# A change to a kernel

A Trainium2 kernel in Tile. Each change is traced through the code before it is run; then its result is given, and at the end why.

## The reference

~~~python
import jax, jax.numpy as jnp
from jax import lax
import numpy as np
D_MODEL = 1024
BATCH = 1
SEQ = 1024
DEPTH = 1
D_MIX = D_MODEL
D_POOL = D_MIX // 2
D_LRU = D_MIX - D_POOL
POOL_WINDOWS = (2, 4, 8, 16)
N_POOL_GROUPS = len(POOL_WINDOWS)
POOL_GROUP_WIDTH = D_POOL // N_POOL_GROUPS
LRU_HEADS = 8
LRU_BLOCK = D_LRU // LRU_HEADS
CONV_WIDTH = 4
LRU_C = 8.0
D_FF = 4 * D_MODEL
PLE_DIM = 256
RMS_EPS = 1e-6
D_IN_PROJ = D_POOL + D_LRU + D_LRU
kernel_name = "hybrid_pool_rglru_block"
def rms_norm(x, g):
    xf = x.astype(jnp.float32)
    y = xf * lax.rsqrt(jnp.mean(xf * xf, axis=-1, keepdims=True) + RMS_EPS)
    return (y * g.astype(jnp.float32)).astype(x.dtype)
def multiscale_pool_mixer(u, pool_w, pool_b, pool_scale):
    B, S, _ = u.shape
    ug = u.reshape(B, S, N_POOL_GROUPS, POOL_GROUP_WIDTH).astype(jnp.float32)
    csum = jnp.cumsum(ug, axis=1)
    t = jnp.arange(S)
    outs = []
    for g, w in enumerate(POOL_WINDOWS):
        c = csum[:, :, g]
        c_lag = jnp.pad(c, ((0, 0), (w, 0), (0, 0)))[:, :S]
        count = jnp.minimum(t + 1, w).astype(jnp.float32)
        outs.append((c - c_lag) / count[None, :, None] - ug[:, :, g])
    d = jnp.stack(outs, axis=2).astype(u.dtype)
    y = jnp.einsum('bsgc,gcd->bsgd', d, pool_w) + pool_b
    return y.reshape(B, S, D_POOL) * pool_scale
def causal_depthwise_conv(u, w, b):
    S = u.shape[1]
    upad = jnp.pad(u, ((0, 0), (CONV_WIDTH - 1, 0), (0, 0)))
    y = b
    for k in range(CONV_WIDTH):
        y = y + upad[:, k:k + S] * w[k]
    return y
def _linear_recurrence_combine(c1, c2):
    a1, b1 = c1
    a2, b2 = c2
    return a1 * a2, a2 * b1 + b2
def rg_lru(u, gate_a_w, gate_a_b, gate_x_w, gate_x_b, lru_L):
    B, S, W = u.shape
    uh = u.reshape(B, S, LRU_HEADS, LRU_BLOCK)
    r = jax.nn.sigmoid(jnp.einsum('bshi,hij->bshj', uh, gate_a_w) + gate_a_b).reshape(B, S, W)
    i = jax.nn.sigmoid(jnp.einsum('bshi,hij->bshj', uh, gate_x_w) + gate_x_b).reshape(B, S, W)
    log_a = LRU_C * r.astype(jnp.float32) * jax.nn.log_sigmoid(lru_L.astype(jnp.float32))
    a = jnp.exp(log_a)
    mult = jnp.sqrt(-jnp.expm1(2.0 * log_a))
    is_first = (jnp.arange(S) == 0)[None, :, None]
    mult = jnp.where(is_first, 1.0, mult)
    b = mult * (i * u).astype(jnp.float32)
    _, h = lax.associative_scan(_linear_recurrence_combine, (a, b), axis=1)
    return h.astype(u.dtype)
def setup_inputs(seed: int = 0) -> dict:
    key = jax.random.key(seed)
    ks = jax.random.split(key, 24)
    f32 = jnp.float32
    nrm = lambda k, shape, scale: jax.random.normal(k, shape, f32) * scale
    gain = lambda k, shape: 1.0 + 0.05 * jax.random.normal(k, shape, f32)
    L = DEPTH
    rad = jnp.sqrt(jax.random.uniform(ks[12], (L, D_LRU), f32, 0.9 ** 2, 0.999 ** 2))
    lru_L = jnp.log(rad) - jnp.log1p(-rad)
    return {
        "x": jax.random.normal(ks[0], (BATCH, SEQ, D_MODEL), f32),
        "p": jax.random.normal(ks[1], (DEPTH, BATCH, SEQ, PLE_DIM), f32),
        "norm_mix_g": gain(ks[2], (L, D_MODEL)),
        "w_in": nrm(ks[3], (L, D_MODEL, D_IN_PROJ), D_MODEL ** -0.5),
        "pool_w": nrm(ks[4], (L, N_POOL_GROUPS, POOL_GROUP_WIDTH, POOL_GROUP_WIDTH), POOL_GROUP_WIDTH ** -0.5),
        "pool_b": nrm(ks[5], (L, N_POOL_GROUPS, POOL_GROUP_WIDTH), 0.01),
        "pool_scale": gain(ks[6], (L, D_POOL)),
        "conv_w": nrm(ks[7], (L, CONV_WIDTH, D_LRU), CONV_WIDTH ** -0.5),
        "conv_b": nrm(ks[8], (L, D_LRU), 0.01),
        "gate_a_w": nrm(ks[9], (L, LRU_HEADS, LRU_BLOCK, LRU_BLOCK), LRU_BLOCK ** -0.5),
        "gate_a_b": nrm(ks[10], (L, LRU_HEADS, LRU_BLOCK), 0.01),
        "gate_x_w": nrm(ks[11], (L, LRU_HEADS, LRU_BLOCK, LRU_BLOCK), LRU_BLOCK ** -0.5),
        "gate_x_b": nrm(ks[13], (L, LRU_HEADS, LRU_BLOCK), 0.01),
        "lru_L": lru_L,
        "w_out": nrm(ks[14], (L, D_MIX, D_MODEL), D_MIX ** -0.5),
        "norm_mlp_g": gain(ks[15], (L, D_MODEL)),
        "w_up": nrm(ks[16], (L, D_MODEL, D_FF), D_MODEL ** -0.5),
        "w_down": nrm(ks[17], (L, D_FF, D_MODEL), D_FF ** -0.5),
        "norm_ple_g": gain(ks[18], (L, D_MODEL)),
        "w_ple_gate": nrm(ks[19], (L, D_MODEL, D_MODEL), D_MODEL ** -0.5),
        "b_ple_gate": nrm(ks[20], (L, D_MODEL), 0.01),
        "w_ple_proj": nrm(ks[21], (L, PLE_DIM, D_MODEL), PLE_DIM ** -0.5),
        "norm_final_g": gain(ks[22], (D_MODEL,)),
    }
def reference(x, p, norm_mix_g, w_in, pool_w, pool_b, pool_scale, conv_w, conv_b,
              gate_a_w, gate_a_b, gate_x_w, gate_x_b, lru_L, w_out, norm_mlp_g,
              w_up, w_down, norm_ple_g, w_ple_gate, b_ple_gate, w_ple_proj, norm_final_g):
    h = x
    for l in range(DEPTH):
        z = rms_norm(h, norm_mix_g[l])
        proj = z @ w_in[l]
        u_pool = proj[..., :D_POOL]
        u_lru = proj[..., D_POOL:D_POOL + D_LRU]
        u_gate = proj[..., D_POOL + D_LRU:]
        y_pool = multiscale_pool_mixer(u_pool, pool_w[l], pool_b[l], pool_scale[l])
        xb = causal_depthwise_conv(u_lru, conv_w[l], conv_b[l])
        y_lru = rg_lru(xb, gate_a_w[l], gate_a_b[l], gate_x_w[l], gate_x_b[l], lru_L[l])
        y_lru = y_lru * jax.nn.gelu(u_gate)
        h = h + jnp.concatenate([y_pool, y_lru], axis=-1) @ w_out[l]
        z = rms_norm(h, norm_mlp_g[l])
        h = h + jnp.square(jax.nn.relu(z @ w_up[l])) @ w_down[l]
        z = rms_norm(h, norm_ple_g[l])
        gate = jax.nn.sigmoid(z @ w_ple_gate[l] + b_ple_gate[l])
        h = h + gate * (p[l] @ w_ple_proj[l])
    return rms_norm(h, norm_final_g)
_drawn_inputs = setup_inputs
def setup_inputs(seed=0):
    import zlib
    import numpy as np
    out = dict(_drawn_inputs(seed))
    spreads = {}
    factors = {'pool_b': 8.0,
     'conv_b': 6.399,
     'gate_a_b': 64.0,
     'gate_x_b': 64.0,
     'norm_ple_g': 23.814,
     'b_ple_gate': 200.0}
    for name, (base, spread) in spreads.items():
        noise = np.random.default_rng([zlib.crc32(name.encode()), seed]).standard_normal(out[name].shape)
        drawn = base * np.exp(spread * noise) if base else spread * noise
        out[name] = __import__('jax').numpy.asarray(drawn.astype(out[name].dtype))
    for name, factor in factors.items():
        out[name] = (out[name] * factor).astype(out[name].dtype)
    return out
~~~

## The kernel

This version passes the check below. Parts that the changes do not touch are left out, as marked.

~~~python
from contextlib import ExitStack
import concourse.bass as bass
import concourse.tile as tile
from concourse import mybir
from concourse._compat import with_exitstack
F32 = mybir.dt.float32
F32R = mybir.dt.float32r
AF = mybir.ActivationFunctionType
ALU = mybir.AluOpType
P = 128
S = 1024
D = 1024
DFF = 4096
HALF = 512
EPS = 1e-6
WARM = 17
LATER = ((), (0, 1), (2, 3), (4, 5), (6, 7), (), ())
LAST_POOL = (3, 6)
GROUPS = (slice(0, 512), slice(512, 768), slice(768, 1024))
NT = D // P
ORDER = ((0, 1, 2, 3, 4, 5, 6, 7), (2, 3, 4, 5, 6, 7, 0, 1), (0, 1, 4, 5, 6, 7, 2, 3))
FETCH = ((0, 1, 2, 3), (0, 1), (2, 3))
NLRU = 4
# ... lines 24 to 32 stand in the diff
for _name, _w in (
    ("g_mix", 8), ("g_mlp", 8), ("g_ple", 8), ("g_fin", 8), ("pool_b", 4), ("pool_s", 4),
    ("conv_w", 16), ("conv_b", 4), ("ga_b", 4), ("gx_b", 4), ("lru_l", 4), ("b_ple", 8),
):
    COLS[_name] = _n
    _n += _w
NVEC = _n
@with_exitstack
def block_kernel(
    ctx: ExitStack,
    tc: tile.TileContext,
    xT: bass.AP,
    pT: bass.AP,
    vec: bass.AP,
    w_lru: bass.AP,
    w_in: bass.AP,
    pool_w: bass.AP,
    gates: bass.AP,
    w_out: bass.AP,
    w_up: bass.AP,
    w_down: bass.AP,
    w_gate: bass.AP,
    w_proj: bass.AP,
    outT: bass.AP,
):
    nc = tc.nc
    pool = ctx.enter_context(tc.tile_pool(name="pool", bufs=1))
    wp = ctx.enter_context(tc.tile_pool(name="wp", bufs=2))
    pp = ctx.enter_context(tc.tile_pool(name="pp", bufs=2, space=bass.MemoryType.PSUM))
    pd = ctx.enter_context(tc.tile_pool(name="pd", bufs=4, space=bass.MemoryType.PSUM))
    def fixed(name, dt):
        return pool.tile([P, S], dt, name=name)
    h_all = pool.tile([P, NT, S], F32, name="h")
# ... lines 66 to 80 stand in the diff
        if one or len(turn) % 2 == 1:
            return [(slice(0, S), banks(name))]
        return [(hs, bank(f"{name}_{hs.start}")) for hs in HALVES]
    def f32(ap):
        return ap.bitcast(F32)
    def col(name, i):
        c = COLS[name] + i
        return vecs[:, c : c + 1]
    def split(src, hi, lo, g=None, eng=None):
        if g is None:
            nc.scalar.activation(hi, src, AF.Copy)
            (eng or nc.vector).tensor_tensor(lo, src, f32(hi), ALU.subtract)
# ... lines 93 to 145 stand in the diff
    def small_weights(name, raw):
        hi, lo = HL[:, 2], HL[:, 3]
        split(raw, hi, lo)
        return hi, lo
    def mm(parts, whi, wlo, zhi, zlo, first, last):
        outs = [
            (slice(hs.start + n, hs.start + min(n + HALF, w)), ps[:, n : min(n + HALF, w)])
            for hs, ps in parts
            for w in (hs.stop - hs.start,)
            for n in range(0, w, HALF)
        ]
        for w, z in ((whi, zhi), (whi, zlo), (wlo, zhi)):
            for hs, ps in outs:
                nc.tensor.matmul(
                    ps, w, z[:, hs],
                    start=first and z is zhi and w is whi,
                    stop=last and w is wlo,
                )
    def kblk(t, k):
        return t[:, k * P : (k + 1) * P]
# ... lines 166 to 172 left out
    nc.scalar.activation(eps, ones_f[:, :1], AF.Copy, scale=EPS)
# ... lines 174 to 177 left out
    class Norm:
        def __init__(self, name, acc, tmp, eng=None):
            self.name, self.acc, self.tmp = name, acc, tmp
            self.eng = eng or nc.vector
            self.n = {}
        def add(self, t, hs=slice(0, S)):
            n = self.n.get(hs.start, 0)
            if n == 0:
                nc.scalar.activation(self.acc[:, hs], t[:, hs], AF.Square)
            else:
                sq = self.tmp[n % len(self.tmp)][:, hs]
                nc.scalar.activation(sq, t[:, hs], AF.Square)
                self.eng.tensor_tensor(self.acc[:, hs], self.acc[:, hs], sq, ALU.add)
            self.n[hs.start] = n + 1
        def sums(self, halves=HALVES):
            parts = []
            for hs in halves:
                n = hs.stop - hs.start
                j = (hs.start // HALF) % 2
                hi, lo = HL[:, 2 * j, :n], HL[:, 2 * j + 1, :n]
                o = bank(f"{self.name}_ps{hs.start}")[:, :n]
                nc.vector.tensor_copy(hi, self.acc[:, hs])
                nc.vector.tensor_tensor(lo, self.acc[:, hs], f32(hi), ALU.subtract)
                nc.tensor.matmul(o, ones, hi, start=True, stop=False)
                nc.tensor.matmul(o, ones, lo, start=False, stop=True)
                parts.append((hs, o))
            return parts
        def sums_of(self, hs, squares):
            o = bank(f"{self.name}_ps{hs.start}")[:, : hs.stop - hs.start]
            for n, sq in enumerate(squares):
                nc.tensor.matmul(o, ones_f, sq, start=n == 0, stop=n == len(squares) - 1)
            return [(hs, o)]
        def rstd(self, out, parts=None):
            for hs, o in parts or self.sums():
                nc.scalar.activation(out[:, hs], o, AF.Sqrt, bias=eps, scale=1.0 / D)
                nc.vector.reciprocal(out[:, hs], out[:, hs])
    norm = Norm("n0", T[0], T[1:3], nc.gpsimd)
    ps_l = [psum(f"ps_l{o}") for o in range(3)]
    for _ in range(WARM):
        nc.tensor.matmul(ps_l[2][0][1][:, :P], ones, ones, start=True, stop=True)
    for k in range(NT):
        for hs in HALVES if k == 0 else (slice(0, S),):
            nc.sync.dma_start(H[k][:, hs], xT[k * P : (k + 1) * P, hs])
            split(H[k][:, hs], A[k][0][:, hs], A[k][1][:, hs], col("g_mix", k))
            if hs.start == 0:
                if k == 0:
                    ask()
                elif k == 1:
                    ask()
                whi, wlo = weights() if k else asked.pop(0)
        norm.add(H[k])
        if k == NT - 1:
            norm.rstd(R)
        for o in range(3):
            mm(ps_l[o], kblk(whi, o), kblk(wlo, o), *A[k], k == 0, k == NT - 1)
    nc.gpsimd.memset(T[5], 0.0)
    rv = T[5].rearrange("p (n a t c) -> p n a t c", n=2, a=2, t=2)
    for pair in range(2):
        for a in range(2):
            for par in range(2):
                r = slice(64 * par, 64 * par + 64)
                nc.sync.dma_start(rv[r, pair, a, :, r], gates[pair, a, par])
# ... lines 240 to 242 left out
    neg, e, s, s2, poly, cpos, cneg = (sp[:, i] for i in range(7))
    nc.vector.tensor_scalar_mul(neg, lv, -1.0)
    nc.vector.tensor_tensor(e, lv, neg, ALU.max)
    nc.scalar.activation(e, e, AF.Exp, scale=-1.0)
    nc.vector.tensor_scalar_add(s, e, 2.0)
    nc.vector.reciprocal(s, s)
    nc.vector.tensor_tensor(s, s, e, ALU.mult)
# ... lines 250 to 258 left out
    def project(i):
        whi, wlo = weights()
        ps = psum(f"ps_i{i}")
        for k in range(NT):
            mm(ps, kblk(whi, k), kblk(wlo, k), *A[k], k == 0, k == NT - 1)
        return ps
    def normed(dst, parts):
        for hs, ps in parts:
            nc.vector.tensor_tensor(dst[:, hs], ps, R[:, hs], ALU.mult)
    def conv(o, ps):
        u, xb = (H[6], T[4])[o % 2], H[o]
        normed(u, ps)
        nc.scalar.activation(
            xb, u, AF.Identity, bias=col("conv_b", o), scale=col("conv_w", 4 * o + TAPS - 1)
        )
        for j in range(1, TAPS):
            nc.vector.scalar_tensor_tensor(
                xb[:, j:], u[:, : S - j], col("conv_w", 4 * o + TAPS - 1 - j), xb[:, j:],
                ALU.mult, ALU.add,
            )
        split(xb, *B[4 + o])
    LSETS = ((H[4], H[5], H[6]), (H[7], T[3], T[4]))
    gate_w, mix_w = {}, {}
    def ask_gates(pair):
        gate_w[pair] = small_weights(f"gw{pair}", T[5][:, pair * HALF : (pair + 1) * HALF])
    def ask_mix():
        raw = wp.tile([P, S], F32, tag="raw", name="pw_raw")[:, :HALF]
        nc.sync.dma_start(raw, pool_w)
        mix_w[0] = small_weights("pw", raw)
    def lru_gates(pair):
        hi, lo = gate_w[pair]
        for t in range(2):
            o = 2 * pair + t
            ct, rt, _ = LSETS[t]
            for a, (dst, b) in enumerate(((rt, "ga_b"), (ct, "gx_b"))):
                ps = psum(f"ps_g{a}{o}")
                mm(ps, kblk(hi, 2 * a + t), kblk(lo, 2 * a + t), *B[4 + o], True, True)
                for hs, part in ps:
                    nc.scalar.activation(dst[:, hs], part, AF.Sigmoid, bias=col(b, o))
            nc.gpsimd.tensor_tensor(H[o], H[o], ct, ALU.mult)
    def lru_scan(pair):
        for t in range(2):
            o = 2 * pair + t
            a, r, m = LSETS[t]
            nc.scalar.activation(a, r, AF.Exp, scale=cneg[:, o : o + 1])
            nc.scalar.activation(r, r, AF.Tanh, scale=cpos[:, o : o + 1])
            nc.scalar.activation(m, a, AF.Square)
            nc.vector.scalar_tensor_tensor(m, m, 1.0, r, ALU.add, ALU.mult)
        for t in range(2):
            o = 2 * pair + t
# ... lines 309 to 311 left out
            nc.vector.tensor_tensor(m, m, H[o], ALU.mult)
            nc.vector.tensor_tensor_scan(H[o], a, m, 0.0, ALU.mult, ALU.add)
    def gate_out(o, ps):
        g = (T[0], T[1], T[5])[o % 3]
        normed(g, ps)
        nc.scalar.activation(g, g, AF.Gelu_apprx_tanh)
        nc.vector.tensor_tensor(g, g, H[o], ALU.mult)
        split(g, *B[4 + o])
    def pool_windows(g, ps):
        w = WINDOWS[g]
        u, *st = T[:3]
        normed(u, ps)
        cur, step, n = u, 1, 0
        while step < w:
            nxt = st[n % 2]
            nc.gpsimd.tensor_tensor(nxt[:, step:], cur[:, step:], cur[:, : S - step], ALU.add)
            nc.vector.tensor_copy(nxt[:, :step], cur[:, :step])
            cur, step, n = nxt, 2 * step, n + 1
        nc.vector.tensor_tensor(cur[:, : w - 1], cur[:, : w - 1], recip_t[:, : w - 1], ALU.mult)
        nc.vector.tensor_tensor(cur[:, : w - 1], cur[:, : w - 1], u[:, : w - 1], ALU.subtract)
        nc.vector.scalar_tensor_tensor(
            cur[:, w - 1 :], cur[:, w - 1 :], 1.0 / w, u[:, w - 1 :], ALU.mult, ALU.subtract
        )
        split(cur, *B[g])
    def pool_mix(pair):
        whi, wlo = mix_w[0]
        for t in range(2):
            g = 2 * pair + t
            ps = psum(f"ps_p{g}")
            mm(ps, kblk(whi, g), kblk(wlo, g), *B[g], True, True)
            for hs, part in ps:
                nc.vector.tensor_scalar(
                    T[5][:, hs], part, col("pool_b", g), col("pool_s", g), ALU.add, ALU.mult
                )
            split(T[5], *B[g])
# ... lines 347 to 352 left out
    lru_gates(0)
    ask_gates(1)
    pool_windows(1, project(2))
    lru_scan(0)
    ps = project(3)
    lru_gates(1)
    ask_mix()
    pool_windows(2, ps)
    ps = project(4)
    pool_mix(0)
    pool_windows(3, ps)
    gate_out(0, project(5))
    lru_scan(1)
    gate_out(1, project(6))
# ... lines 367 to 373 stand in the diff
        ps = psum(f"ps_o{o}")
        for k in range(NT):
# ... lines 376 to 478 stand in the diff
            nc.sync.dma_start(rp, pT[k * P : (k + 1) * P, :])
            split(rp, *B[k])
# ... lines 481 to 486 stand in the diff
            ps = banks(f"ps_e{g}_{o}")
            pair = ps[:, :HALF], ps[:, HALF:]
        else:
            pair = bank(f"ps_e{g}_{o}"), bank(f"ps_j{g}_{o}")
        return [x[:, : hs.stop - hs.start] for x in pair]
    def ple_gate(g, hs, o, pg):
        if o in FETCH[g]:
# ... lines 494 to 500 stand in the diff
    def ple_out(hs, o, pg, pj, add=True, last=False):
        t = T[3 + o % 2][:, : hs.stop - hs.start]
        hv = H[o][:, hs]
        nc.vector.tensor_tensor(t, pg, R[:, hs], ALU.mult)
        nc.scalar.activation(t, t, AF.Sigmoid, bias=col("b_ple", o))
        if last:
            nc.scalar.activation(root, t[:, :1], AF.Sqrt)
        e = T[3 + (o + last) % 2][:, : hs.stop - hs.start]
        nc.vector.tensor_tensor(e, t, pj, ALU.mult)
        nc.vector.tensor_tensor(hv, hv, e, ALU.add)
        if add:
            fin.add(H[o], hs)
    out_v = outT.rearrange("(o p) s -> p o s", p=P)
    def store(os, hs):
        nc.sync.dma_start(out_v[:, os, hs], h_all[:, os, hs])
    def finish(hs):
        fin.rstd(rfin, fin.sums((hs,)))
        for o in range(NT):
            hv = H[o][:, hs]
            nc.vector.scalar_tensor_tensor(hv, hv, col("g_fin", o), rfin[:, hs], ALU.mult, ALU.mult)
            if o % 4 == 3:
                store(slice(o - 3, o + 1), hs)
    def finish_last(hs, tiles, end, squares):
        fin.rstd(rfin, fin.sums_of(hs, squares))
        for n, o in enumerate(tiles):
            hv = H[o][:, hs]
            eng = nc.gpsimd if n in LAST_POOL else nc.vector
            eng.tensor_tensor(hv, hv, rfin[:, hs], ALU.mult)
            if n % 2 == 1:
                store(slice(o - 1, o + 1), hs)
        hv = H[end][:, hs]
        nc.vector.scalar_tensor_tensor(hv, hv, col("g_fin", end), rfin[:, hs], ALU.mult, ALU.mult)
        store(slice(end - 1, end + 1), hs)
    for g, hs in enumerate(GROUPS):
        for n, o in enumerate(ORDER[g]):
            pg, pj = ple_psum(g, hs, o)
            if g == 0 and n < 2:
# ... lines 538 to 548 stand in the diff
                ple_proj(hs, o, pj)
                ple_gate(g, hs, o, pg)
            if g == 0 and 1 <= n < 5:
                raw = wp.tile([P, S], F32, tag="raw", name=f"wg0_{n + 3}_raw")
                nc.sync.dma_start(raw, w_gate[n + 3])
                split(raw, *B[n + 3], eng=nc.gpsimd)
                gate_p[n + 3] = B[n + 3]
            end = g == len(GROUPS) - 1
            if g > 0 or n > 1:
# ... lines 558 to 564 stand in the diff
                hv = H[o][:, hs]
                if n >= 6:
                    sq = T[1 + n % 2][:, hs]
                    nc.scalar.activation(sq, hv, AF.Square)
                    squares.append(sq)
                if n < NT - 1:
                    nc.scalar.activation(hv, hv, AF.Identity, scale=col("g_fin", o))
# ... lines 572 to 577 stand in the diff
    w_up, w_down, norm_ple_g, w_ple_gate, b_ple_gate, w_ple_proj, norm_final_g,
):
    import numpy as np
    import concourse.bacc as bacc
    from concourse.bass_utils import run_bass_kernel_spmd
    def c(a):
        return np.ascontiguousarray(a)
    def cols(a):
        return np.asarray(a).reshape(-1, P).T
    def tiles(w):
        w = np.asarray(w)
        return c(w.reshape(w.shape[0] // P, P, w.shape[1] // P, P).transpose(2, 1, 0, 3)).reshape(
            w.shape[1] // P, P, w.shape[0]
        )
    wi = np.asarray(w_in)[0]
    first = wi[:, 512 : 512 + 3 * P]
    rest = np.concatenate([wi[:, 512 + 3 * P : 1024], wi[:, :512], wi[:, 1024:]], axis=1)
    conv = np.asarray(conv_w)[0].reshape(TAPS, NLRU, P).transpose(2, 1, 0).reshape(P, NLRU * TAPS)
    vec = np.concatenate(
        [
            cols(norm_mix_g), cols(norm_mlp_g), cols(norm_ple_g), cols(norm_final_g), cols(pool_b),
            cols(pool_scale), conv, cols(conv_b), cols(gate_a_b), cols(gate_x_b), cols(lru_L),
            cols(b_ple_gate),
        ],
        axis=1,
# ... lines 603 to 609 stand in the diff
        "vec": c(vec),
        "w_lru": c(first),
        "w_in": tiles(rest),
# ... lines 613 to 620 stand in the diff
    nc = bacc.Bacc("TRN2", target_bir_lowering=False, num_devices=1, dynamic_dma_scratch_size=2048)
    args = [
        nc.dram_tensor(f"in_{n}", a.shape, mybir.dt.from_np(a.dtype), kind="ExternalInput").ap()
        for n, a in ins.items()
    ]
    args.append(nc.dram_tensor("outT", (D, S), F32, kind="ExternalOutput").ap())
    with tile.TileContext(nc) as tc:
        block_kernel(tc, *args)
    r = run_bass_kernel_spmd(nc, [{f"in_{n}": a for n, a in ins.items()}], core_ids=[0])
    return c(r.results[0]["outT"].T)[None]
~~~

## The check

Each version is built for the chip and then run in the instruction-level simulator with its race detector on. The run must end, and the outputs must be finite and agree with the reference within bounds. A version can fail by a data race, a semaphore race, a deadlock, NaN or inf, wrong values, a read of memory that it has not written, or a refusal by the build. The simulator fills memory that was never written with NaN and refuses most reads of bytes that still belong to an earlier tile. Tile gives a tile its slot at its first write; tiles of one tag take their slots in the order in which the code first writes them, while other ready work may be reordered; a deadlock over slots is found when the kernel is built.

## Change 1, to the kernel above

~~~diff
--- before.py
+++ after.py
@@ -24,9 +24,9 @@
 NPOOL = 4
 WINDOWS = (2, 4, 8, 16)
 TAPS = 4
-CHUNK = 4
-Q = 2 * P
+CHUNK = 8
 NCHUNK = DFF // P // CHUNK
+NPAIR = DFF // P // 2
 PLE = 256
 COLS = {}
 _n = 0
@@ -66,15 +66,28 @@
     H = [h_all[:, i] for i in range(NT)]
     T = [fixed(f"t{i}", F32) for i in range(6)]
     A = [(fixed(f"ah{i}", F32R), fixed(f"al{i}", F32R)) for i in range(NT)]
-    B = [(fixed(f"bh{i}", F32R), fixed(f"bl{i}", F32R)) for i in range(NT)]
+    spaces = {}
+    def space(name, n, dt):
+        spaces[name] = ExitStack()
+        sb = spaces[name].enter_context(tc.tile_pool(name=name, bufs=1))
+        return [sb.tile([P, S], dt, name=f"{name}{i}") for i in range(n)]
+    def leave(name):
+        spaces.pop(name).close()
+    def pairs(tiles):
+        return list(zip(tiles[::2], tiles[1::2]))
     R = fixed("rstd", F32)
     HL = pool.tile([P, 4, HALF], F32R, name="hl")
-    hl = HL.rearrange("p a b -> p (a b)")
+    dram = ctx.enter_context(tc.tile_pool(name="act", bufs=1, space=bass.MemoryType.DRAM))
+    ACT = [
+        [[dram.tile([P, S], F32, name=f"act{c}_{ij}_{tp}") for tp in range(2)] for ij in range(4)]
+        for c in range(NCHUNK)
+    ]
+    B = pairs(space("y", 12, F32R)) + pairs(space("y2", 4, F32R))
     def bank(name):
         return pd.tile([P, HALF], F32, tag="pd", name=name)
     def banks(name):
         return pp.tile([P, S], F32, tag="pp", name=name)
-    HALVES = (slice(0, HALF), slice(HALF, S))
+    HALVES = FIRST, SECOND = slice(0, HALF), slice(HALF, S)
     turn = []
     def psum(name, one=False):
         turn.append(name)
@@ -93,53 +106,118 @@
         else:
             nc.scalar.activation(hi, src, AF.Identity, scale=g)
             nc.vector.scalar_tensor_tensor(lo, src, g, f32(hi), ALU.mult, ALU.subtract)
+    def raw_tile(name):
+        return wp.tile([P, S], F32, tag="raw", name=f"{name}_raw")
+    def weight_tiles(name):
+        return [wp.tile([P, S], F32R, tag=f"w{x}", name=f"{name}_{x}") for x in ("hi", "lo")]
     def load_weights(src, name, width=S, eng=None):
-        raw = wp.tile([P, S], F32, tag="raw", name=f"{name}_raw")[:, :width]
-        hi = wp.tile([P, S], F32R, tag="whi", name=f"{name}_hi")[:, :width]
-        lo = wp.tile([P, S], F32R, tag="wlo", name=f"{name}_lo")[:, :width]
+        raw = raw_tile(name)[:, :width]
+        hi, lo = (t[:, :width] for t in weight_tiles(name))
         nc.sync.dma_start(raw, src)
         split(raw, hi, lo, eng=eng)
         return hi, lo
-    SUMS = (
-        (T[4], B[7][0], B[7][1]),
-        (T[5], hl[:, :S], hl[:, S:]),
-    )
-    pairs = []
-    def load_pair(src, name):
-        raw = wp.tile([P, S], F32, tag="raw", name=f"{name}_raw")
-        hi = wp.tile([P, S], F32R, tag="whi", name=f"{name}_hi")
-        lo = wp.tile([P, S], F32R, tag="wlo", name=f"{name}_lo")
-        nc.sync.dma_start(raw, src)
-        sums, shi, slo = SUMS[len(pairs) % 2]
-        pairs.append(name)
-        a11, a12, a21, a22 = (raw[:, i * Q : (i + 1) * Q] for i in range(4))
-        s1, s2, s4 = (sums[:, i * Q : (i + 1) * Q] for i in range(3))
-        nc.gpsimd.tensor_tensor(s1, a21, a22, ALU.add)
-        nc.gpsimd.tensor_tensor(s2, s1, a11, ALU.subtract)
-        nc.gpsimd.tensor_tensor(s4, a12, s2, ALU.subtract)
-        nc.gpsimd.tensor_tensor(a21, a11, a21, ALU.subtract)
-        split(raw, hi, lo)
-        split(sums[:, : 3 * Q], shi[:, : 3 * Q], slo[:, : 3 * Q])
-        def at(t, i):
-            return t[:, i * Q : (i + 1) * Q]
-        main = {n: (at(hi, i), at(lo, i)) for i, n in enumerate(("A11", "A12", "S3", "A22"))}
-        return main | {n: (at(shi, i), at(slo, i)) for i, n in enumerate(("S1", "S2", "S4"))}
-    todo = [(w_lru[k * P : (k + 1) * P, :], f"wl{k}", 3 * P, None) for k in range(NT)]
-    todo += [(w_in[i], f"wi{i}", S, nc.gpsimd if i < 3 else None) for i in range(9)]
-    todo += [(w_out[o], f"wo{o}", S, None) for o in range(NT)]
-    todo += [(w_up[f], f"wu{f}", S, None) for f in range(CHUNK)]
-    for c in range(NCHUNK):
-        fs = [f for f in range((c + 1) * CHUNK, (c + 2) * CHUNK) if f < DFF // P]
-        ups = [(w_up[f], f"wu{f}", S, None) for f in fs]
-        todo += ups[:2] + [(w_down[c, q], f"wd{c}_{q}") for q in range(NT // 2)] + ups[2:]
+    def split_weights(name, *srcs):
+        hi, lo = weight_tiles(name)
+        n = 0
+        for src in srcs:
+            w = src.shape[-1]
+            split(src, hi[:, n : n + w], lo[:, n : n + w])
+            n += w
+        return [(hi[:, hs], lo[:, hs]) for hs in HALVES]
+    def gp(op, to, x, y):
+        nc.gpsimd.tensor_tensor(to, x, y, op)
+    up_raw, up_spare = {}, []
+    def load_up(m):
+        if m >= NPAIR:
+            return
+        up_raw[m] = [raw_tile(f"wu{m}_{i}") for i in range(2)] if m % 2 == 0 else up_spare[:2]
+        for i, hs in enumerate((slice(0, S), slice(S, 2 * S))):
+            nc.sync.dma_start(up_raw[m][i], w_up[m][:, hs])
+    def up_blocks(m):
+        a, b = up_raw[m]
+        return a, b, a[:, FIRST], a[:, SECOND], b[:, FIRST], b[:, SECOND]
+    def up_step(m, step):
+        name = f"wu{m}_{step}"
+        if m == 0:
+            if step == 0:
+                load_up(0)
+            a, b, a11, a12, a21, a22 = up_blocks(0)
+            s1, s2 = (R[:, hs] for hs in HALVES)
+            if step == 0:
+                gp(ALU.add, s1, a21, a22)
+                gp(ALU.subtract, s2, s1, a11)
+                gp(ALU.subtract, a21, a11, a21)
+                return split_weights(name, s2, a21)
+            if step == 1:
+                w = split_weights(name, a22, s1)
+                load_up(1)
+                return w
+            if step == 2:
+                w = split_weights(name, a)
+                gp(ALU.subtract, a12, a12, s2)
+                return w
+            return split_weights(name, a12)
+        a, b, a11, a12, a21, a22 = up_blocks(m)
+        s1 = T[5][:, HALVES[m % 2]]
+        if step == 0:
+            w = split_weights(name, a)
+            gp(ALU.add, s1, a21, a22)
+            gp(ALU.subtract, a21, a11, a21)
+            return w
+        if step == 1:
+            gp(ALU.subtract, a11, s1, a11)
+            gp(ALU.subtract, a12, a12, a11)
+            w = split_weights(name, a)
+            load_up(m + 1)
+            return w
+        return split_weights(name, b if step == 2 else s1)
+    W, X = {}, {}
+    TYPES = ("P1", "P2", "P6", "P7", "P4", "P5", "P3")
+    def load_w(c, ij):
+        if c < NCHUNK:
+            for qp in range(2):
+                load_w_part(c, ij, qp)
+    def load_w_part(c, ij, qp):
+        if c < NCHUNK:
+            nc.sync.dma_start(W[ij, qp], w_down[c, ij, qp])
+    def load_x_part(c, ij, tp):
+        if c < NCHUNK:
+            nc.sync.dma_start(X[ij, tp], ACT[c][ij][tp])
+    def down_step(c, kind, qp):
+        name = f"wd{c}_{kind}_{qp}"
+        w11, w12, w21, w22 = (W[ij, qp] for ij in range(4))
+        s1 = T[4 + qp]
+        if kind == "P1":
+            return split_weights(name, w11)
+        if kind == "P2":
+            w = split_weights(name, w12)
+            gp(ALU.add, s1, w21, w22)
+            gp(ALU.subtract, w21, w11, w21)
+            gp(ALU.subtract, w11, s1, w11)
+            gp(ALU.subtract, w12, w12, w11)
+            return w
+        src, ij = {"P6": (w11, 0), "P7": (w21, 2), "P4": (w22, 3), "P5": (s1, None), "P3": (w12, 1)}[kind]
+        w = split_weights(name, src)
+        if ij is not None:
+            load_w_part(c + 1, ij, qp)
+        return w
+    todo = [(load_weights, w_lru[k * P : (k + 1) * P, :], f"wl{k}", 3 * P) for k in range(NT)]
+    todo += [(load_weights, w_in[i], f"wi{i}", S, nc.gpsimd if i < 3 else None) for i in range(9)]
+    todo += [(load_weights, w_out[o], f"wo{o}") for o in range(NT)]
+    todo += [(up_step, m, step) for m in range(NPAIR) for step in range(4)]
+    todo += [
+        (down_step, c, kind, qp) for c in range(NCHUNK) for kind in TYPES for qp in range(2)
+    ]
     for g, os in enumerate(FETCH):
-        todo += [(w_gate[o], f"wg{g}_{o}", S, nc.gpsimd if g else None) for o in os]
+        todo += [
+            (load_weights, w_gate[o], f"wg{g}_{o}", S, nc.gpsimd if g else None) for o in os
+        ]
     todo.reverse()
     asked = []
     def ask():
         if todo:
-            args = todo.pop()
-            asked.append(load_weights(*args) if len(args) == 4 else load_pair(*args))
+            fn, *args = todo.pop()
+            asked.append(fn(*args))
     def weights():
         ask()
         return asked.pop(0)
@@ -367,7 +445,7 @@
     pool_mix(1)
     gate_out(2, project(7))
     gate_out(3, project(8))
-    norm = Norm("n1", T[0], T[1:3])
+    norm = Norm("n1", T[4], T[5:])
     for o in range(NT):
         whi, wlo = weights()
         nc.sync.dma_start(H[o], xT[o * P : (o + 1) * P, :])
@@ -376,103 +454,217 @@
             mm(ps, kblk(whi, k), kblk(wlo, k), *B[k], k == 0, k == NT - 1)
         for hs, part in ps:
             nc.vector.tensor_tensor(H[o][:, hs], H[o][:, hs], part, ALU.add)
-        split(H[o], *A[o], col("g_mlp", o))
         norm.add(H[o])
-    pend = []
-    FIRST, SECOND = HALVES
-    def up(f):
-        whi, wlo = weights()
-        ps = psum(f"ps_u{f}", f >= CHUNK)
-        for k in range(NT):
-            mm(ps, kblk(whi, k), kblk(wlo, k), *A[k], k == 0, k == NT - 1)
-        pend.append((f, ps))
-        if f == 0:
-            return
-        if f == 1:
-            norm.rstd(R)
-        for f, ps in pend:
-            t = T[f % 2]
-            for hs, part in ps:
-                nc.vector.scalar_tensor_tensor(t[:, hs], part, 0.0, R[:, hs], ALU.max, ALU.mult)
-            nc.scalar.activation(t, t, AF.Square)
-        pend.clear()
-        if f % 2 == 1:
-            b11, b12 = (T[0][:, hs] for hs in HALVES)
-            b21, b22 = (T[1][:, hs] for hs in HALVES)
-            t1, t2 = (T[2][:, hs] for hs in HALVES)
-            t4 = T[3][:, HALVES[f % CHUNK // 2]]
-            nc.vector.tensor_tensor(t1, b12, b11, ALU.subtract)
-            nc.vector.tensor_tensor(t2, b22, t1, ALU.subtract)
-            nc.vector.tensor_tensor(b12, b22, b12, ALU.subtract)
-            nc.vector.tensor_tensor(t4, b21, t2, ALU.subtract)
-    def split_acts(t):
-        for i in range(3):
-            split(T[i], *B[3 * t + i])
-        hs = HALVES[t]
-        split(T[3][:, hs], B[6][0][:, hs], B[6][1][:, hs])
-    ACTS = {"B11": (0, 0), "T3": (0, 1), "B21": (1, 0), "B22": (1, 1), "T1": (2, 0), "T2": (2, 1)}
-    def product(name, w, a):
-        ps = bank(name)
-        whi, wlo = w
-        for t in range(2):
-            if a == "T4":
-                (zhi, zlo), hs = B[6], HALVES[t]
+        z = T[o % 2]
+        nc.scalar.activation(z, H[o], AF.Identity, scale=col("g_mlp", o))
+        if o % 2 == 1:
+            z11, z12, z21, z22 = (T[i][:, hs] for i in range(2) for hs in HALVES)
+            t2, t3, t4, t1 = (T[i][:, hs] for i in (2, 3) for hs in HALVES)
+            for to, x, y in ((t1, z12, z11), (t2, z22, t1), (t3, z22, z12), (t4, z21, t2)):
+                nc.vector.tensor_tensor(to, x, y, ALU.subtract)
+            split(T[2], *A[o // 2])
+            split(T[3], *A[4 + o // 2])
+    def half(pair, i):
+        return pair[0][:, HALVES[i]], pair[1][:, HALVES[i]]
+    def up_operand(kind, t):
+        if kind in ("P6", "P7"):
+            return half(A[t], int(kind == "P7"))
+        if kind in ("P4", "P5"):
+            return half(A[4 + t], int(kind == "P5"))
+        if kind in ("P1", "P2"):
+            return half(B[t], int(kind == "P2"))
+        return half(B[4 + t // 2], t % 2)
+    def mlp_bank(name):
+        turn.append(name)
+        return banks(name)[:, :HALF] if len(turn) % 3 == 0 else bank(name)
+    def product(ps, w, operand, ts=range(4)):
+        (whi, wlo) = w
+        for t in ts:
+            zhi, zlo = operand(t)
+            mm([(FIRST, ps)], kblk(whi, t), kblk(wlo, t), zhi, zlo, t == 0, t == 3)
+    def add(to, x, y=None, eng=None):
+        (eng or nc.vector).tensor_tensor(to, to if y is None else y, x, ALU.add)
+    def up_sums(m):
+        c1, c2 = T[2 * (m % 2)], T[2 * (m % 2) + 1]
+        c11, c12, c21, c22 = (c[:, hs] for c in (c1, c2) for hs in HALVES)
+        return c1, c2, c11, c12, c21, c22, T[4 if m else 5][:, HALVES[m % 2]]
+    def finish_up(m, c1, c2):
+        c, t = divmod(m, 4)
+        for i, x in enumerate((c1, c2)):
+            nc.vector.scalar_tensor_tensor(x, x, 0.0, R, ALU.max, ALU.mult)
+            nc.scalar.activation(x, x, AF.Square)
+            for j, hs in enumerate(HALVES):
+                nc.sync.dma_start(ACT[c][2 * i + j][t // 2][:, HALVES[t % 2]], x[:, hs])
+    def copy(to, x):
+        nc.scalar.activation(to, x, AF.Copy)
+    leave("y2")
+    up_spare += space("wu", 4, F32)
+    for o in range(0, NT, 2):
+        t = o // 2
+        for i in range(2):
+            split(H[o + i][:, FIRST], *half(B[t], i), col("g_mlp", o + i))
+    for o in range(1, NT, 2):
+        t = o // 2
+        split(H[o][:, SECOND], *half(B[4 + t // 2], t % 2), col("g_mlp", o))
+    def up_first():
+        c1, c2, c11, c12, c21, c22, s = up_sums(0)
+        ps = {}
+        ws = {}
+        for kinds in (("P6", "P7"), ("P4", "P5")):
+            for kind, w in zip(kinds, weights()):
+                ws[kind] = w
+                ps[kind] = mlp_bank(f"ps_{kind}_u0")
+                product(ps[kind], w, lambda t, kind=kind: up_operand(kind, t), range(3))
+        for kind in ("P6", "P7", "P4", "P5"):
+            product(ps[kind], ws[kind], lambda t, kind=kind: up_operand(kind, t), range(3, 4))
+        copy(s, ps["P6"])
+        add(c22, ps["P7"], s)
+        add(c21, ps["P4"], c22)
+        add(c22, ps["P5"])
+        add(c12, ps["P5"], s)
+        norm.rstd(R)
+        ws["P1"], ws["P2"] = weights()
+        ws["P3"], _ = weights()
+        for kind in ("P1", "P2", "P3"):
+            x = ps[kind] = mlp_bank(f"ps_{kind}_u0")
+            product(x, ws[kind], lambda t, kind=kind: up_operand(kind, t))
+            if kind == "P1":
+                copy(c11, x)
+                for to in (c12, c21, c22):
+                    add(to, x)
             else:
-                i, h = ACTS[a]
-                (zhi, zlo), hs = B[3 * t + i], HALVES[h]
-            mm([(hs, ps)], kblk(whi, t), kblk(wlo, t), zhi, zlo, t == 0, t == 1)
-        return ps
-    def down(c, after=None):
-        u = T[3][:, SECOND]
+                add(c11 if kind == "P2" else c12, x)
+        finish_up(0, c1, c2)
+    def up_pair(m):
+        c1, c2, c11, c12, c21, c22, s = up_sums(m)
+        def of(kind, w):
+            ps = mlp_bank(f"ps_{kind}_u{m}")
+            product(ps, w, lambda t: up_operand(kind, t))
+            return ps
+        wa, wb = weights()
+        copy(s, of("P1", wa))
+        add(c11, of("P2", wb), s)
+        wa, wb = weights()
+        copy(c12, of("P3", wb))
+        add(s, of("P6", wa))
+        wa, wb = weights()
+        if m == NPAIR - 1:
+            open_down()
+        add(c22, of("P7", wa), s)
+        if m == NPAIR - 1:
+            prepare(0)
+            prepare(1)
+        add(c21, of("P4", wb), c22)
+        wa, _ = weights()
+        p5 = of("P5", wa)
+        add(c22, p5)
+        add(c12, p5)
+        add(c12, s, eng=nc.gpsimd)
+        finish_up(m, c1, c2)
+        if m == NPAIR - 1:
+            for tp in range(2):
+                sums(tp)
+    NOPS = NCHUNK * len(TYPES)
+    def ring(n):
+        i = n % 3 if n < NOPS - len(TYPES) else n % 2
+        return A[2 * i : 2 * i + 2]
+    ring_of = [(n % 3 if n < NOPS - len(TYPES) else (n - NOPS + len(TYPES)) % 2) for n in range(NOPS)]
+    ready = [0]
+    def open_down():
+        leave("wu")
+        leave("y")
+        tiles = space("wd", 16, F32)
+        for i in range(4):
+            for j in range(2):
+                W[i, j] = tiles[2 * i + j]
+                X[i, j] = tiles[8 + 2 * i + j]
+        for j in range(2):
+            load_x_part(0, 0, j)
+            load_w_part(0, 0, j)
+        for i, l in ((2, 1), (1, 2), (3, 3)):
+            for j in range(2):
+                load_x_part(0, i, j)
+                load_w_part(0, l, j)
+    def sums(tp):
+        x11, x12, x21, x22 = (X[ij, tp] for ij in range(4))
+        t1 = T[2 + tp]
+        gp(ALU.subtract, t1, x12, x11)
+        gp(ALU.subtract, x11, x22, t1)
+        gp(ALU.subtract, x12, x22, x12)
+        gp(ALU.subtract, x21, x21, x11)
+    def prepare(n):
+        assert n == ready[0]
+        ready[0] += 1
+        c, kind = n // len(TYPES), TYPES[n % len(TYPES)]
+        for tp in range(2):
+            x11, x12, x21, x22 = (X[ij, tp] for ij in range(4))
+            t1 = T[2 + tp]
+            src, ij = {
+                "P1": (x11, None), "P2": (x21, None), "P6": (x11, 0), "P7": (x12, 1),
+                "P4": (x21, 2), "P5": (t1, None), "P3": (x22, 3),
+            }[kind]
+            split(src, *A[2 * ring_of[n] + tp])
+            if kind == "P2" and n > 1:
+                sums(tp)
+            if ij is not None:
+                load_x_part(c + 1, ij, tp)
+    def prepare_ahead(n):
+        while ready[0] < NOPS and ready[0] <= n + 2 and ring_of[ready[0]] not in ring_of[n : ready[0]]:
+            prepare(ready[0])
+    def z3(k, hs):
+        pair = A[4 + k // 2] if hs.start < HALF else A[k // 2]
+        n = (k % 2) * HALF + hs.start % HALF
+        return [x[:, n : n + hs.stop - hs.start] for x in pair]
+    def ple_in(o, hs, norm):
+        split(H[o][:, hs], *z3(o, hs), col("g_ple", o))
+        norm.add(H[o], hs)
+    def down(n):
+        c, kind = divmod(n, len(TYPES))
+        kind = TYPES[kind]
+        last = c == NCHUNK - 1
+        def operand(t):
+            return half(A[2 * ring_of[n] + t // 2], t % 2)
         for q in range(NT // 2):
-            w = weights()
+            if q % 2 == 0:
+                ws = weights()
+            if q == int(not last):
+                prepare_ahead(n)
+            if q == 2 and n == NOPS - 1:
+                open_ple()
             d1, d2 = 2 * q, 2 * q + 1
             c11, c12, c21, c22 = (H[d][:, hs] for d in (d1, d2) for hs in HALVES)
-            def of(n, a, b):
-                return product(f"ps_{n}_{c}_{q}", w[a], b)
-            def add(to, x, eng=nc.vector):
-                eng.tensor_tensor(to, to, x, ALU.add)
-            p1 = of("p1", "A11", "B11")
-            add(c11, p1)
-            nc.scalar.activation(u, p1, AF.Copy)
-            add(c11, of("p2", "A12", "B21"))
-            if after is not None:
-                after(d1)
-            p7 = of("p7", "S3", "T3")
-            add(c21, p7)
-            add(c22, p7)
-            add(c21, of("p4", "A22", "T4"))
-            add(u, of("p6", "S2", "T2"))
-            add(c21, u, nc.gpsimd)
-            if after is not None:
-                after(d2)
-            p5 = of("p5", "S1", "T1")
-            add(c12, p5)
-            add(c22, p5)
-            add(c12, of("p3", "S4", "B22"))
-            add(c22, u, nc.gpsimd)
-            add(c12, u, nc.gpsimd)
-    norm2 = Norm("n2", T[0], T[1:3], nc.gpsimd)
-    def ple_in(o, hs=FIRST):
-        split(H[o][:, hs], A[o][0][:, hs], A[o][1][:, hs], col("g_ple", o))
-        norm2.add(H[o], hs)
-    for f in range(CHUNK):
-        up(f)
-        if f % 2 == 1:
-            split_acts(f // 2)
-    for c in range(NCHUNK - 1):
-        up((c + 1) * CHUNK)
-        up((c + 1) * CHUNK + 1)
-        down(c)
-        split_acts(0)
-        up((c + 1) * CHUNK + 2)
-        up((c + 1) * CHUNK + 3)
-        split_acts(1)
-    down(NCHUNK - 1, ple_in)
-    fin = Norm("n3", T[0], T[1:3])
-    rfin = T[5]
-    gate_p, held, squares = {}, [], [T[0][:, GROUPS[-1]]]
-    root = pool.tile([P, 1], F32, name="root")
+            u = T[q // 2][:, HALVES[q % 2]]
+            x = mlp_bank(f"ps_{kind}_d{c}_{q}")
+            product(x, ws[q % 2], operand)
+            if kind == "P1":
+                copy(u, x)
+                add(c11, x)
+            elif kind == "P2":
+                add(c11, x)
+                if last:
+                    ple_in(d1, FIRST, norm2)
+            elif kind == "P6":
+                add(u, x)
+                add(c12, u, eng=nc.gpsimd)
+            elif kind == "P7":
+                add(u, x)
+                add(c21, u, eng=nc.gpsimd)
+                add(c22, u, eng=nc.gpsimd)
+            elif kind == "P4":
+                add(c21, x)
+                if last:
+                    ple_in(d2, FIRST, norm2)
+            elif kind == "P5":
+                add(c12, x)
+                add(c22, x)
+            else:
+                add(c12, x)
+        if last and kind == "P5":
+            norm2.rstd(R, norm2.sums((FIRST,)))
+    def open_ple():
+        leave("wd")
+        B[:] = pairs(space("ple", 16, F32R))
+        ple_operands()
     ple = []
     def ple_operands():
         for k, (rp, rw) in enumerate(((T[4], T[5]), (T[3], T[4]))):
@@ -481,6 +673,17 @@
             nc.sync.dma_start(rw, w_proj[k * P : (k + 1) * P, :])
             split(rw, *B[2 + k])
             ple.append((*B[k], *B[2 + k]))
+    up_first()
+    for m in range(1, NPAIR):
+        up_pair(m)
+    norm2 = Norm("n2", X[0, 0], [X[0, 1]])
+    for n in range(NOPS):
+        down(n)
+    norm2 = Norm("n2b", T[0], T[1:3])
+    fin = Norm("n3", T[0], T[1:3])
+    rfin = T[5]
+    gate_p, held, squares = {}, [], [T[0][:, GROUPS[-1]]]
+    root = pool.tile([P, 1], F32, name="root")
     def ple_psum(g, hs, o):
         turn.append(o)
         if len(turn) % 2 == 1:
@@ -494,7 +697,8 @@
             gate_p[o] = weights()
         whi, wlo = gate_p[o]
         for k in range(NT):
-            mm([(hs, pg)], kblk(whi, k), kblk(wlo, k), *A[k], k == 0, k == NT - 1)
+            zhi, zlo = z3(k, hs)
+            mm([(slice(0, hs.stop - hs.start), pg)], kblk(whi, k), kblk(wlo, k), zhi, zlo, k == 0, k == NT - 1)
     def ple_proj(hs, o, pj):
         for k, (hi, lo, wh, wl) in enumerate(ple):
             mm([(hs, pj)], kblk(wh, o), kblk(wl, o), hi, lo, k == 0, k == len(ple) - 1)
@@ -538,11 +742,9 @@
                 ple_gate(g, hs, o, pg)
                 held.append((o, pg, pj))
                 if n == 0:
-                    ple_operands()
                     continue
                 for o, pg, pj in held:
                     ple_proj(hs, o, pj)
-                norm2.rstd(R, norm2.sums((hs,)))
                 for o, pg, pj in held:
                     ple_out(hs, o, pg, pj)
             else:
@@ -558,7 +760,7 @@
                 ple_out(hs, o, pg, pj, not end or n < 6, end and n == NT - 1)
             if g == 0 and n > 0:
                 for o in LATER[n - 1]:
-                    ple_in(o, SECOND)
+                    ple_in(o, SECOND, norm2)
                 if n == NT - 2:
                     norm2.rstd(R, norm2.sums((SECOND,)))
             if end:
@@ -572,6 +774,7 @@
             if g > 0 and n == 2:
                 finish(GROUPS[g - 1])
     finish_last(GROUPS[-1], ORDER[-1][:-1], ORDER[-1][-1], squares)
+    leave("ple")
 def kernel(
     x, p, norm_mix_g, w_in, pool_w, pool_b, pool_scale, conv_w, conv_b,
     gate_a_w, gate_a_b, gate_x_w, gate_x_b, lru_L, w_out, norm_mlp_g,
@@ -603,7 +806,9 @@
     )
     gates = np.stack([np.asarray(g)[0].reshape(2, 2, 2, 64, 64) for g in (gate_a_w, gate_x_w)])
     gates = gates.transpose(1, 0, 3, 4, 2, 5)
-    wd = np.asarray(w_down)[0].reshape(NCHUNK, CHUNK // 2, 2, P, NT // 2, 2, P)
+    wu = np.asarray(w_up)[0].reshape(NT // 2, 2, P, NPAIR, 2, P).transpose(3, 2, 4, 1, 0, 5)
+    wd = np.asarray(w_down)[0].reshape(NCHUNK, CHUNK // 2, 2, P, 2, 2, 2, P)
+    wd = wd.transpose(0, 6, 2, 4, 3, 5, 1, 7)
     ins = {
         "xT": c(np.asarray(x)[0].T),
         "pT": c(np.asarray(p)[0, 0].T),
@@ -613,8 +818,8 @@
         "pool_w": c(np.asarray(pool_w)[0].transpose(1, 0, 2)).reshape(P, NPOOL * P),
         "gates": c(gates),
         "w_out": tiles(np.asarray(w_out)[0]),
-        "w_up": tiles(np.asarray(w_up)[0]),
-        "w_down": c(wd.transpose(0, 4, 3, 5, 2, 1, 6)).reshape(NCHUNK, NT // 2, P, 2 * CHUNK * P),
+        "w_up": c(wu).reshape(NPAIR, P, 2 * D),
+        "w_down": c(wd).reshape(NCHUNK, 4, 2, P, S),
         "w_gate": tiles(np.asarray(w_ple_gate)[0]),
         "w_proj": c(np.asarray(w_ple_proj)[0]),
     }
~~~

### Trace

1. Hunks in order.
- Constants: `CHUNK` 4→8, so `NCHUNK` = 4 and `NPAIR` = 16; `Q` goes.
- Memory: fixed `B` becomes stacked pools `y` (12 tiles) and `y2` (4), later `wu` (4), `wd` (16) and `ple` (16); DRAM tiles `ACT` are new.
- Weights: `load_pair` goes; `up_step`, `down_step` and a function-valued `todo` come.
- `w_out` loop: norm in `T[4]`/`T[5]`, Winograd sums of z into `A`.
- MLP: `up_first`, `up_pair`, `down(n)`, a ring over `A`, `prepare`, `ple_in` inside the last chunk, `open_ple`.
- PLE: operands through `z3`; first-half rstd moved; `leave("ple")`.
- Host: new layouts of `w_up` and `w_down`.

2. Space. Old `B` was 16 tiles of 4 KiB, 64 KiB per partition. The new peaks are y+y2 = 48+16, y+wu = 48+16, wd = 64 and ple = 64. The total does not grow. Closings are last-in first-out: y2; then wu, y; then wd; then ple at the end. `up_spare[2:]` is never written or read.

3. Ask depth. Could `down_step` run before `W` exists? At k=0 there is one `ask()` and a plain pop, leaving 0. At k=1 there are `ask()` and `weights()`, leaving 1. From there each `weights()` call asks one item ahead. In `up_pair(15)` the third `weights()` asks step 3 of pair 15, then `open_down()` runs, and the fourth asks `down_step(0,"P1",0)`. `W` is filled by then. The left-out lines 347 to 352 could hold another `ask()`; the printed lines give depth 1, which fits the two slots of `whi`.

4. Weight slots in `up_first`. Call 2 returns step 1 and asks step 2, a third `whi` tile, while step 0 is still wanted by the `range(3, 4)` products written later. Is there a cycle? Those products read steps 0 and 1, `A[3]`, `A[7]` and four PSUM tiles already open. None needs step 2, so they can be scheduled first and free the slot. Likewise `ws["P3"], _ = weights()` asks (1,0), which waits for the P1/P2 products; they do not need (1,0). Four open accumulators take at most two `pp` and three `pd` slots, within 2 and 4.

5. Host layouts. `wu` has axes (m, p, j, i, t, col): a = A11|A12, b = A21|A22, column t*128, K tile 2t+i. `wd` has (c, j, i, qp, p, q%2, t, col): index 2j+i, K tile 8c+2t+i, output 4qp+2(q%2)+j = 2q+j. Each row is 2·4·128 = 1024. Both agree with `kblk(whi, t)` and `ws[q % 2]`.

6. Up operands. T[2] = T2|T3 goes to `A[t]`, T[3] = T4|T1 to `A[4+t]`. P6/P7 read `A[t]` halves 0/1 and P4/P5 read `A[4+t]`. P1/P2 read `B[t]` = z11|z21, P3 reads z22 from `B[4+t//2]`. All six B pairs lie in `y`; `y2` is left after the last `w_out` product. Weights for m=0: s1 = A21+A22, s2 = s1−A11, a21 = A11−A21, and a12−s2 after P2's split. For m≥1, step 1 gives S2|S4, read as `wa` (P6) and `wb` (P3). The names match.

7. Sums. c11 = P1+P2; c12 = P3+P5+P1+P6; c22 = P1+P6+P7+P5; c21 = P1+P6+P7+P4. `up_first` reaches the same in another order, adding P1 to the three others. Only VectorE and ScalarE read PSUM; the `gp` operands and the c12+s add are SBUF. That suits the Trainium skill's PSUM page, which bars GpSimd from PSUM.

8. Does R die early? For m=0, s1,s2 live in R. The last reader, `a12 - s2` of step 2, is asked by call 2, before `norm.rstd(R)`. The acc `T[4]` survives because `s` for m=0 is `T[5]` first half; (1,0) writes `T[5]` second half. Later s uses `T[4]` halves and s1 `T[5]` halves, alternating with m.

9. Raw buffers. Even m uses two `raw` slots, odd m `up_spare[:2]`. `load_up(1)` is called in step (0,1), after `up_spare += space("wu", ...)`. `load_up(2)` is called in (1,1), after all splits of m=0. At m=15 the spare's last split (step 2) precedes `leave("wu")`. P1, P2 and P3 precede `leave("y")`.

10. Changeover. `prepare(0)` and `prepare(1)` write `A[0..3]` after the P7 product of m=15; P4/P5 still read only `A[4..7]`. `sums(tp)` overwrites T[2],T[3] after `finish_up(15)` has read them as c1,c2. X comes from `ACT[0]`, written by m=0..3: slot 2i+j, tile t//2, half t%2, as `operand(t)` expects.

11. Ring, by hand. n=0: prepare 2 into ring 2. n=1: prepare 3 into ring 0, whose op 0 is done. Middle: at n=6, prepare(8) splits x21, then runs `sums`; x12, x21, x22 of chunk 1 were asked at prepares 3, 4, 6, and t1 was split at 5. End: n=19 prepares 21 (ring 0), n=20 prepares 22 (ring 1). At n=21 item 23 has ring 0, which is busy, so it is skipped. n=22 at q=0 prepares 23, then 24, 25, 26 and 27 one by one. None is missing at its product.

12. Down weights. P2's step splits w12, then forms S1 in `T[4+qp]` and S3, S2, S4 in place. Reloads follow the last split of each: 0 after P6, 2 after P7, 3 after P4, 1 after P3. s1 in `T[4+qp]` stays until P5; u uses T[0],T[1]; t1 uses T[2],T[3]. These are disjoint.

13. Does `norm2` over `X[0,0]`,`X[0,1]` spoil x11? First write: n=22, q=0, after the product. Last reader: prepare(23), earlier in the same q=0 by `q == int(not last)`. Reloads for c=4 are guarded. `ple_in` writes `A[4..7]`, last read by n=20 and in the up phase. H first halves are final: d1 at P2, d2 at P4 after the u adds of P7. Eight squares are in before P5's rstd.

14. `open_ple` at n=27, q=2 follows the last W split (P3, qp 1, asked at q=0) and the last X use. It overwrites T[3..5]; t1 and s1 were read at P5. `n2b` gathers SECOND in `T[0]`, `fin` gathers FIRST; both are written before read. `z3` for SECOND writes `A[0..3]` after all downs. For 256 wide groups n = 0 or 256 plus the k half, and `mm` gets `slice(0, 256)`, so no slice is shifted twice. `ple_proj` keeps absolute `hs` on the full B tiles.

15. Weighing. No fault is found. The riskiest new access is the norm accumulator in `X[0, 0]`, closed by `if q == int(not last): prepare_ahead(n)` running before `ple_in`. Next are the weight slots held across asks in `up_first`, closed by the independence of the later products. What remains is pool closing and DRAM-tile handling in the builder. The forecast is that the check is passed.

Verdict before the run: it passes the check (chance of passing: 85 in 100).

### Result

The version passed the check.

## Why change 1 passed

A near version gave wrong values:

~~~text
output 0 (1, 1024, 1024): relative error 7.901e-01 (under 2e-2 is asked for); farthest at (0, 685, 75): -2.265310764312744 for 2.718259572982788
~~~

From that version to this one:

~~~diff
--- before.py
+++ after.py
@@ -562,4 +562,7 @@
         add(c12, s, eng=nc.gpsimd)
         finish_up(m, c1, c2)
+        if m == NPAIR - 1:
+            for tp in range(2):
+                sums(tp)
     NOPS = NCHUNK * len(TYPES)
     def ring(n):
@@ -583,4 +586,11 @@
                 load_x_part(0, i, j)
                 load_w_part(0, l, j)
+    def sums(tp):
+        x11, x12, x21, x22 = (X[ij, tp] for ij in range(4))
+        t1 = T[2 + tp]
+        gp(ALU.subtract, t1, x12, x11)
+        gp(ALU.subtract, x11, x22, t1)
+        gp(ALU.subtract, x12, x22, x12)
+        gp(ALU.subtract, x21, x21, x11)
     def prepare(n):
         assert n == ready[0]
@@ -595,9 +605,6 @@
             }[kind]
             split(src, *A[2 * ring_of[n] + tp])
-            if kind == "P2":
-                gp(ALU.subtract, t1, x12, x11)
-                gp(ALU.subtract, x11, x22, t1)
-                gp(ALU.subtract, x12, x22, x12)
-                gp(ALU.subtract, x21, x21, x11)
+            if kind == "P2" and n > 1:
+                sums(tp)
             if ij is not None:
                 load_x_part(c + 1, ij, tp)
~~~

The place most easily broken is the handover at pair 15. `up_sums(15)` puts c1 and c2 in T[2] and T[3], and `t1 = T[2 + tp]` names the same two tiles. `prepare(0)` and `prepare(1)` run in the middle of `up_pair(15)`, after P7 is added and before P4 and P5 are.

In the near version `prepare(1)`, kind P2, formed the sums at once, so it wrote x12 − x11 of chunk 0 over the finished parts of c11, c12 and c22; c21 was not yet formed, and P4's add then built it from the spoiled c22. `finish_up` then scaled and squared that mixture into `ACT[3]`. It also left its squares where `prepare(5)` expects t1 for P5 of chunk 0. Tile ordered the conflicting accesses as the code wrote them, so nothing raced; the values were finite and wrong, which fits the message's relative error of 7.901e-01. The message names no tile, so how much of the error each of the two damages made is not known.

This version guards with `if kind == "P2" and n > 1:` and calls `sums(tp)` after `finish_up(m, c1, c2)`. By then `prepare(0)` and `prepare(1)` have split the unmodified x11 and x21. The deciding rule comes from the code: dependency tracking keeps the written order, but does not make two values in one tile survive each other.

On a chip. No chip run of this version is shown, and a pass in the simulator leaves that open.

The trace in hindsight. The forecast was right. Step 10 decided it: sums write T[2] and T[3] only "after `finish_up(15)` has read them as c1,c2". The final step ranked the norm accumulator in `X[0, 0]` as riskiest; that access does close, but the near version's fault lay at step 10's place. Step 3 leaned on the omitted lines 347 to 352 for ask depth and said so. The pass settles, for the checker, the doubts about nested pool closing, DRAM tiles and weight slots held across asks in `up_first`.

To carry over. When work for the next phase is moved ahead into the last iteration of the current one, list every scratch tile it writes and check that none still holds a live value of that iteration under its index parity (here T[2] and T[3] at m = 15).
